# Hybrid block: differential attention, mLSTM heads and a gated feed-forward layer

A Trainium2 kernel in raw Bass, and a series of changes to it. Each change is traced through the code, then its result is given.

The sync engine streams the weights in chunks of 128 by 1024 through the four slots of `w_raw`. ScalarE rounds each chunk to float32r in `w_hi`, VectorE writes the remainder to `w_lo`, and the PE accumulates three products per tile (high by low, low by high, high by high) in the PSUM banks `acc` and `aux`. The transposed input `xt` arrives in parts and is split in the same way into `act_hi` and `act_lo`, while `small_work` fits norms, gates, attention and mLSTM steps between the chunks. The feed-forward layer adds its two last column passes into `res`, which is then stored to the output. All order between engines comes from explicit semaphores, among them `raw_landed`, `hi_done`, `lo_done`, `chunk_used`, `x_lo_done`, `bank_done`, `out_ready` and `out_stored`.

## The inputs

The reference program's inputs, by name, type and shape:

~~~text
x: float32 [1, 256, 2048]
norm1_w: float32 [1, 2048]
w_in: float32 [1, 2048, 6152]
conv_w: float32 [1, 4, 1024]
conv_b: float32 [1, 1024]
i_bias: float32 [1, 4]
f_bias: float32 [1, 4]
m_norm_w: float32 [1, 4, 256]
q_norm_w: float32 [1, 128]
k_norm_w: float32 [1, 128]
lambda_q1: float32 [1, 128]
lambda_k1: float32 [1, 128]
lambda_q2: float32 [1, 128]
lambda_k2: float32 [1, 128]
a_norm_w: float32 [1, 4, 256]
w_out: float32 [1, 2048, 2048]
norm2_w: float32 [1, 2048]
w_gate: float32 [1, 2048, 5632]
w_up: float32 [1, 2048, 5632]
w_down: float32 [1, 5632, 2048]
~~~

## The kernel

This version passes the check below. Parts that the changes do not touch are left out, as marked.

~~~python
import math
from contextlib import ExitStack
import numpy as np
import concourse.bass as bass
from concourse import mybir
F32 = mybir.dt.float32
F32R = mybir.dt.float32r
ALU = mybir.AluOpType
ACT = mybir.ActivationFunctionType
AX = mybir.AxisListType
P = 128
SEQ = 256
TT = SEQ // P
D = 2048
KT = D // P
D_FF = 5632
KF = D_FF // P
NG = 512
CH = 2 * NG
HEADS = 4
DQK = 128
DV = 256
CONV_W = 4
EPS = 1e-6
NEG = -1e30
LAM_INIT = 0.8 - 0.6 * math.exp(-0.3 * 0)
SCALE = DQK ** -0.5
RAW = 4
SPLIT = 4
WARM = 8
C_MQK, C_MV, C_MO, C_IF = 0, 1024, 2048, 3072
C_AQ, C_AK, C_AV = 3080, 4104, 5128
G_AQ, G_AK, G_AV, G_MQ, G_MK, G_MV, G_MO = 0, 2, 4, 6, 7, 8, 10
IN_COLS = [C_AQ + NG * g for g in range(6)] + [NG * g for g in range(6)]
IF_W = 16
GC = KT // 2
IN_CHUNKS = len(IN_COLS) * GC
OUT0 = IN_CHUNKS
OUT_GROUPS = D // NG
FF0 = OUT0 + OUT_GROUPS * GC
FF_SLICES = D_FF // NG
FF_CHUNKS = 2 * GC
DOWN0 = FF0 + FF_SLICES * FF_CHUNKS
CHUNKS = DOWN0 + 2 * KF
R_N1, R_N2, R_MN, R_AN, R_CW, R_CB, R_QN, R_KN, R_LAM = 0, 16, 32, 40, 48, 80, 88, 89, 90
N_PAR = 94
AT_GATES, AT_GATE_TURN, AT_ROWS, AT_COLS = 10, 14, 18, 28
AT_SCORE = [39 + 5 * h for h in range(HEADS)]
AT_PT = [p + 4 for p in AT_SCORE]
AT_PV = [p + 5 for p in AT_SCORE]
AT_Y = [p + 7 for p in AT_SCORE]
AT_CONV = [GC * (G_MQ + 1) + 7, GC * (G_MK + 1) + 7]
AT_MS = [73 + 4 * h for h in range(HEADS)]
AT_MPV = [p + 4 for p in AT_MS]
AT_MY = [94, 99]
LAG = 3
def hybrid_block_kernel(nc, x, x_turned, params, gate_bias, gate_w, weights, out):
    ctx = ExitStack()
    with ctx:
        def sb(name, shape, dt=F32, stack=ctx, parts=P):
            return stack.enter_context(nc.sbuf_tensor(name, [parts] + shape, dt))
        def sem(name):
            return ctx.enter_context(nc.semaphore(name))
# ... lines 64 to 159 left out
        sb("hid_pad", [1024], F32, ff)
        hid_lo = sb("hid_lo", [KF, SEQ], F32R, ff)
        ff.close()
        acc = [ctx.enter_context(nc.psum_tensor(f"acc{i}", [P, NG], F32)) for i in range(4)]
        aux = [ctx.enter_context(nc.psum_tensor(f"aux{i}", [P, NG], F32)) for i in range(4)]
        first_landed = sem("first_landed")
        first_hi = sem("first_hi")
        first_lo = sem("first_lo")
        warm_ready = sem("warm_ready")
        raw_landed = [sem(f"raw_landed{s}") for s in range(RAW)]
        hi_done = sem("hi_done")
        lo_done = sem("lo_done")
        chunk_used = sem("chunk_used")
        acc_free = sem("acc_free")
        x_landed = [sem(f"x_landed{b}") for b in range(4)]
        xt_landed = [sem(f"xt_landed{b}") for b in range(5)]
        par_landed = sem("par_landed")
        wif_landed = sem("wif_landed")
        bias_landed = sem("bias_landed")
        zeroed = sem("zeroed")
        const_ready = sem("const_ready")
        ident_ready = sem("ident_ready")
        x_hi_done = sem("x_hi_done")
        x_lo_done = sem("x_lo_done")
        gate_sums_ready = sem("gate_sums_ready")
        gates_summed = sem("gates_summed")
        turned = sem("turned")
        scaled_ready = sem("scaled_ready")
        turn_hi = sem("turn_hi")
        turn_lo = sem("turn_lo")
        x_squared = sem("x_squared")
# ... lines 191 to 244 left out
        x1_root = sem("x1_root")
        r2_ready = sem("r2_ready")
        gate_act = sem("gate_act")
        hid_ready = sem("hid_ready")
        hid_turned = sem("hid_turned")
        hid_hi_done = sem("hid_hi_done")
        hid_lo_done = sem("hid_lo_done")
        bank_done = sem("bank_done")
        out_ready = sem("out_ready")
        out_stored = sem("out_stored")
        act_step = sem("act_step")
        dve_step = sem("dve_step")
        w_t = weights.rearrange("c p n -> p c n")
        x_t = x[0].rearrange("(t p) n -> p t n", p=P)
        out_t = out[0].rearrange("(t p) n -> p t n", p=P)
        xt_parts = (slice(0, 2), slice(2, 4), slice(4, 8), slice(8, 12), slice(12, 16))
        block = ctx.enter_context(nc.Block())
        @block.sync
        def _(sp):
            def load(n, slot):
                sp.dma_start(w_raw[:, slot:slot + 1, :], w_t[:, n, :]).then_inc(raw_landed[slot], 16)
            sp.dma_start(xt[:, xt_parts[0], :], x_turned[:, xt_parts[0], :]).then_inc(xt_landed[0], 16)
            sp.dma_start(w_raw[:, 0:1, 0:NG], w_t[:, 0:1, 0:NG]).then_inc(first_landed, 16)
            sp.dma_start(w_raw[:, 0:1, NG:CH], w_t[:, 0:1, NG:CH]).then_inc(raw_landed[0], 16)
            for n in range(1, 8):
                if n < 5:
                    sp.dma_start(xt[:, xt_parts[n], :], x_turned[:, xt_parts[n], :]).then_inc(xt_landed[n], 16)
                if n >= RAW:
                    c = slice(NG * (n - RAW), NG * (n - RAW + 1))
                    sp.dma_start(res[:, :, c], x_t[:, :, c]).then_inc(x_landed[n - RAW], 16)
                    sp.wait_ge(lo_done, n - (RAW - 1))
                load(slice(n, n + 1), n % RAW)
            with sp.Fori(2, CHUNKS // RAW) as i:
                for k in range(RAW):
                    sp.wait_ge(lo_done, i * RAW + (k - (RAW - 1)))
                    load(bass.ds(i * RAW + k, 1), k)
            for j in range(8):
                col, t = NG * (j // 2), j % 2
                sp.wait_ge(out_ready, j + 1)
                sp.dma_start(out_t[:, t, col:col + NG], res[:, t, col:col + NG]).then_inc(out_stored, 16)
            sp.wait_ge(out_stored, 16 * 8)
        @block.gpsimd
        def _(pool):
            pool.memset(ident[:], 0.0).then_inc(zeroed, 1)
            pool.wait_ge(zeroed, 1)
            pool.affine_select(out=ident[:], in_=ident[:], compare_op=ALU.not_equal, fill=1.0, base=0,
                               pattern=[[-1, P]], channel_multiplier=1).then_inc(ident_ready, 1)
            pool.memset(causal[:], 0.0).then_inc(zeroed, 1)
            pool.memset(chunk_mask[:], 0.0).then_inc(zeroed, 1)
            pool.memset(select[:], 0.0).then_inc(zeroed, 1)
            pool.memset(ones[:], 1.0).then_inc(const_ready, 1)
            pool.memset(zero_row[:], 0.0).then_inc(const_ready, 1)
            pool.memset(mv[:, :, :, DV:DV + 1], 1.0).then_inc(const_ready, 1)
            pool.memset(eps, EPS).then_inc(const_ready, 1)
            pool.memset(one_col, 1.0).then_inc(const_ready, 1)
            pool.wait_ge(zeroed, 4)
            pool.affine_select(out=causal[:, 0:P], in_=causal[:, 0:P], compare_op=ALU.is_ge, fill=NEG,
                               base=0, pattern=[[1, P]], channel_multiplier=-1).then_inc(const_ready, 1)
            pool.affine_select(out=chunk_mask[:], in_=chunk_mask[:], compare_op=ALU.is_ge, fill=NEG,
                               base=-64, pattern=[[0, 2], [0, 64]], channel_multiplier=1).then_inc(const_ready, 1)
            pool.affine_select(out=select[:], in_=select[:], compare_op=ALU.not_equal, fill=1.0, base=0,
                               pattern=[[-1, HEADS], [0, P]], channel_multiplier=1).then_inc(const_ready, 1)
            pool.memset(w_if_parts[:, KT * IF_W:].bitcast(F32), 0.0).then_inc(const_ready, 1)
            pool.dma_start(w_if[:], gate_w).then_inc(wif_landed, 16)
            pool.dma_start(bias_if[:], gate_bias).then_inc(bias_landed, 16)
        CONSTS = 9
        parts = (slice(0, P), slice(P, P + SEQ))
        def wif_half(j):
            return w_if_parts[:, 0:KT * IF_W].rearrange("p (k c) -> p k c", k=KT)[:, :, 8 * j:8 * j + 8]
        @block.tensor
        def _(pe):
            def chunk(n, slot, banks, kts, width, hi, lo, first, last, by_bank=False, is_first=False):
                pe.wait_ge(*((first_lo, 1) if is_first else (lo_done, n + 1)))
                for j in range(width):
                    for kk, k in enumerate(kts):
                        if is_first and kk:
                            pe.wait_ge(x_lo_done, 2)
                            pe.wait_ge(lo_done, 1)
                        cols = slice(NG * (kk * width + j), NG * (kk * width + j + 1))
                        for t in range(TT):
                            tok = slice(P * t, P * (t + 1))
                            bank = banks[t][j]
                            pe.matmul(bank[:], hi[:, k, tok], w_lo[:, slot, cols],
                                      start=first and kk == 0, stop=False)
                            pe.matmul(bank[:], lo[:, k, tok], w_hi[:, slot, cols], start=False, stop=False)
                            mm = pe.matmul(bank[:], hi[:, k, tok], w_hi[:, slot, cols], start=False,
                                           stop=last and kk == len(kts) - 1)
                            if by_bank:
                                mm.then_inc(bank_done, 1)
                if not by_bank:
                    mm.then_inc(chunk_used, 1)
            def turn(src, banks, done):
                for t in range(TT):
                    for b in range(4):
                        mm = pe.transpose(banks[t][:, P * b:P * (b + 1)], src[:, t, P * b:P * (b + 1)], ident[:])
                    mm.then_inc(done, 1)
            def gates():
                pe.wait_ge(wif_lo, 1)
                pe.wait_ge(const_ready, CONSTS)
                pe.wait_ge(x_lo_done, KT)
                for k in range(KT):
                    w = w_if_parts[:, IF_W * k:IF_W * k + P]
                    pe.matmul(aux[2][:, 0:SEQ], w, act_hi[:, k, :], start=(k == 0), stop=False)
                    pe.matmul(aux[2][:, 0:SEQ], w, act_lo[:, k, :], start=False, stop=(k == KT - 1))
                pe.matmul(aux[2][:, 288:290], ones[:], lam_prod, start=True, stop=True).then_inc(gates_summed, 1)
            def turn_gates():
                pe.wait_ge(gate_sums_ready, 1)
                for t in range(TT):
                    mm = pe.transpose(aux[2][:, SEQ + IF_W * t:SEQ + IF_W * (t + 1)],
                                      gate_sums[:, P * t:P * (t + 1)], ident[0:IF_W, 0:IF_W])
                mm.then_inc(gates_done, 1)
            def gate_rows():
                pe.wait_ge(gates_read, 1)
                for j in range(2):
                    for t in range(TT):
                        mm = pe.transpose(aux[3][0:HEADS, SEQ * j + P * t:SEQ * j + P * (t + 1)],
                                          gate_cols[:, t, HEADS * j:HEADS * (j + 1)], ident[:])
                mm.then_inc(rows_turned, 1)
            def gate_columns():
                pe.wait_ge(rows_ready, 1)
                pe.wait_ge(lam_read, 1)
                for j, row in enumerate((a_row, neg_m)):
                    for t in range(TT):
                        o = 8 * j + 4 * t
                        mm = pe.transpose(aux[2][:, o:o + 4], row[:, P * t:P * (t + 1)], ident[0:4, 0:4])
                mm.then_inc(cols_turned, 1)
            def scores(h):
                if h == 0:
                    pe.wait_ge(qk_out, 8)
                else:
                    pe.wait_ge(exped, h)
                for c in range(2):
                    b = 2 * h + c
                    pe.matmul(aux[1][:, P * c:P * (c + 1)], aq[:, b, 0:P], ak[:, b, 0:P], start=True, stop=True)
                    mm = pe.matmul(aux[0][:, SEQ * c:SEQ * (c + 1)], aq[:, b, P:SEQ], ak[:, b, :],
                                   start=True, stop=True)
                mm.then_inc(scored, 1)
            def turn_mat(h):
                pe.wait_ge(mat_ready, h + 1)
                if h:
                    pe.wait_ge(mat_out, h)
                for b in range(3):
                    mm = pe.transpose(aux[2][:, P * b:P * (b + 1)], a_mat[:, P * b:P * (b + 1)], ident[:])
                mm.then_inc(mat_turned, 1)
            def attend(h):
                pe.wait_ge(mat_out, h + 1)
                pe.wait_ge(av_ready, 2 * (h // 2 + 1))
                if h:
                    pe.wait_ge(y_mul, h)
                v = slice(DV * h, DV * (h + 1))
                pe.matmul(aux[3][:, 0:DV], a_turn[:, 0:P], av[:, 0, v], start=True, stop=True)
                pe.matmul(aux[3][:, DV:2 * DV], a_turn[:, P:2 * P], av[:, 0, v], start=True, stop=False)
                pe.matmul(aux[3][:, DV:2 * DV], a_turn[:, 2 * P:3 * P], av[:, 1, v],
                          start=False, stop=True).then_inc(pv_done, 1)
            def turn_y(h):
                pe.wait_ge(y_scaled, h + 1)
                for b in range(2):
                    for t in range(TT):
                        mm = pe.transpose(aux[3][:, SEQ * b + P * t:SEQ * b + P * (t + 1)],
                                          stage[:, t, P * b:P * (b + 1)], ident[:])
                mm.then_inc(y_turned, 1)
            def turn_mqk(j):
                pe.wait_ge(stage_ready, 10 + 2 * j)
                if j == 0:
                    pe.wait_ge(exped, HEADS)
                else:
                    pe.wait_ge(conv_done, j)
                for b in range(HEADS):
                    for t in range(TT):
                        o = SEQ * (b % 2) + P * t
                        mm = pe.transpose(aux[b // 2][:, o:o + P], stage[:, t, P * b:P * (b + 1)], ident[:])
                mm.then_inc(m_turned, 1)
            def lstm_scores(h):
                if h == 0:
                    pe.wait_ge(silu_done, 2)
                else:
                    pe.wait_ge(mw_ready, h)
                pe.matmul(aux[0][:, 0:SEQ], mk[:, h, 0:P], mq[:, h, :], start=True, stop=True)
                pe.matmul(aux[0][:, SEQ:SEQ + P], mk[:, h, P:SEQ], mq[:, h, P:SEQ], start=True, stop=True)
                pe.matmul(aux[1][:, 0:SEQ], select[:, h, :], neg_run[:], start=True,
                          stop=True).then_inc(m_scored, 1)
            def lstm_attend(h):
                pe.wait_ge(mw_ready, h + 1)
                pe.wait_ge(mv_ready, 2 * (h // 2 + 1))
                if h == 0:
                    pe.wait_ge(y_mul, HEADS)
                else:
                    pe.wait_ge(mnum_read, 2 * h)
                    pe.wait_ge(msq_done, h)
                pe.matmul(aux[2][:, 0:DV + 1], m_w[:, 0:P], mv[:, 0, h, :], start=True, stop=True)
                pe.matmul(aux[3][:, 0:DV + 1], m_w[:, P:2 * P], mv[:, 0, h, :], start=True, stop=False)
                pe.matmul(aux[3][:, 0:DV + 1], m_w[:, 2 * P:3 * P], mv[:, 1, h, :], start=False,
                          stop=True).then_inc(mpv_done, 1)
# ... lines 438 to 440 left out
            for n in range(IN_CHUNKS):
# ... lines 442 to 444 left out
                if g == 0:
                    pe.wait_ge(x_lo_done, 2 * c + 2 if n else 1)
                banks = acc[2 * (g % 2):2 * (g % 2) + 2]
                chunk(n, n % SPLIT, [[b] for b in banks], (2 * c, 2 * c + 1), 1, act_hi, act_lo,
# ... lines 449 to 481 left out
            for n in range(OUT0, FF0):
                g, c = divmod(n - OUT0, GC)
                if c == 0:
                    if g < 2:
                        pe.wait_ge(acc_free, len(IN_COLS) - 1 + g)
                    else:
                        pe.wait_ge(x1_ready, 2 * (g - 1))
# ... lines 489 to 503 left out
            def ff_slice(i, first):
                n = i * FF_CHUNKS + FF0
                for c in range(FF_CHUNKS):
# ... lines 507 to 520 left out
                    if c == LAG and first:
                        pe.wait_ge(x1_ready, 8)
                        pe.wait_ge(turn_lo, 10)
                        turn(res[:, :, NG * 3:NG * 4], aux[0:2], turned)
                    if c == LAG and not first:
                        turn_hidden(i)
            def turn_hidden(i):
                pe.wait_ge(hid_ready, i * 2)
                pe.wait_ge(hid_lo_done, i * 2 - 2)
                turn(stage, aux[0:2], hid_turned)
            ff_slice(0, True)
            pe.wait_ge(turn_lo, 12)
            with pe.Fori(1, FF_SLICES) as i:
                ff_slice(i, False)
            for p in range(2):
                banks = [[[acc[0], aux[2]], [acc[1], aux[3]]], [[acc[2], aux[0]], [acc[3], aux[1]]]][p]
                for k in range(KF):
                    if p == 0 and k == 0:
# ... lines 539 to 541 left out
                    if p == 0 and k == KF - 4:
                        pe.wait_ge(hid_lo_done, 2 * FF_SLICES)
                    chunk(DOWN0 + p * KF + k, k % SPLIT, banks, (k,), 2, hid_hi, hid_lo,
                          k == 0, k == KF - 1, p == 1 and k == KF - 1)
                    if p == 0 and k == LAG:
                        turn_hidden(FF_SLICES)
        @block.scalar
        def _(act):
            steps = [0]
            def then(ins):
                steps[0] += 1
                ins.then_inc(act_step, 1)
                act.wait_ge(act_step, steps[0])
            def split_hi(n, slot):
                act.wait_ge(raw_landed[slot], 16 * (n // RAW + 1))
                if n >= SPLIT:
                    act.wait_ge(chunk_used, n - (SPLIT - 1))
                act.activation(w_hi[:, slot, :], w_raw[:, slot, :], ACT.Copy).then_inc(hi_done, 1)
            def split_hi_from(start, ahead, c):
                act.wait_ge(raw_landed[c % RAW], ahead * (16 // RAW) + 16 * ((start + c) // RAW + 1))
                act.wait_ge(chunk_used, ahead + (start + c - (SPLIT - 1)))
                act.activation(w_hi[:, c % SPLIT, :], w_raw[:, c % RAW, :], ACT.Copy).then_inc(hi_done, 1)
            def turned_hi(dst, j, t):
                act.wait_ge(scaled_ready, j)
                act.activation(dst, scaled[:, t, :].rearrange("p (k s) -> p k s", k=4),
                               ACT.Copy).then_inc(turn_hi, 1)
            act.dma_start(par[:], params).then_inc(par_landed, 16)
            def x_hi(b):
                act.wait_ge(xt_landed[b], 16)
                for k in range(xt_parts[b].start, xt_parts[b].stop):
                    act.activation(act_hi[:, k, :], xt[:, k, :], ACT.Copy,
                                   scale=par[:, R_N1 + k:R_N1 + k + 1]).then_inc(x_hi_done, 1)
            def x_squares(b):
                act.wait_ge(x_landed[b], 16)
                for t in range(TT):
                    if b:
                        act.wait_ge(x_squared, 2 * b - 1 + t)
                    act.activation(gated[:, t, :], res[:, t, NG * b:NG * (b + 1)], ACT.Square,
                                   accum_out=ss_x[:, t, b:b + 1]).then_inc(x_squared, 1)
            def small_work(n):
                g, c = n // GC, n % GC
                if n < 4:
                    x_hi(n + 1)
                if n in (4, 5, 6, 7):
                    x_squares(n - 4)
                if n == 8:
                    act.wait_ge(x_tot, 1)
                    act.wait_ge(const_ready, CONSTS)
                    act.activation(root, tot, ACT.Sqrt, bias=eps, scale=1.0 / D).then_inc(x_root, 1)
                if n == 9:
                    act.wait_ge(wif_landed, 16)
                    act.activation(wif_half(0), w_if[:], ACT.Copy).then_inc(wif_hi, 1)
                if 1 <= g <= 4 and c == LAG - 1:
                    act.wait_ge(chunk_used, g * GC)
                    banks = acc[2 * ((g - 1) % 2):2 * ((g - 1) % 2) + 2]
                    for t in range(TT):
                        act.activation(gated[:, t, :], banks[t][:], ACT.Square).then_inc(squared, 1)
                if 1 <= g <= 4 and c == LAG:
                    act.wait_ge(qk_var, g)
                    act.activation(qk_root, qk_v, ACT.Sqrt, bias=eps).then_inc(qk_rooted, 1)
                if 1 <= g <= 4 and c == 2 * LAG:
                    dst, w = (aq, R_QN) if g <= 2 else (ak, R_KN)
                    b = 4 * ((g - 1) % 2)
                    for t in range(TT):
# ... lines 606 to 609 left out
                if 5 <= g <= 10 and c == LAG - 1:
                    act.wait_ge(chunk_used, g * GC)
                    banks = acc[2 * ((g - 1) % 2):2 * ((g - 1) % 2) + 2]
                    for t in range(TT):
                        if g - 1 < G_MQ:
                            o = NG * (g - 1 - G_AV)
                            dst, src, done = av[:, t, o:o + NG], banks[t][:], av_ready
                        elif g - 1 < G_MV:
                            dst, src, done = stage[:, t, :], banks[t][:], stage_ready
                            act.wait_ge(y_turned, 3 if g - 1 == G_MQ else 4)
                        else:
                            o = 2 * (g - 1 - G_MV)
                            dst = mv[:, t, o:o + 2, 0:DV]
                            src, done = banks[t][:].rearrange("p (h d) -> p h d", h=2), mv_ready
                        act.activation(dst, src, ACT.Copy, scale=r1[:, t:t + 1]).then_inc(done, 1)
                if n == AT_GATE_TURN + LAG:
# ... lines 626 to 683 left out
                if n in (AT_CONV[0] + 2, AT_CONV[1] + 2):
                    j = int(n > AT_CONV[0] + 2)
                    act.wait_ge(conv_done, j + 1)
                    act.activation((mk if j else mq)[:], conv[:], ACT.Silu).then_inc(silu_done, 1)
                for h in range(HEADS):
                    if n == AT_MS[h] + LAG + 1:
# ... lines 690 to 718 left out
            def x1_squares(g):
                act.wait_ge(x1_ready, 2 * g + 2)
                for t in range(TT):
                    s = act.activation(gated[:, t, :], res[:, t, NG * g:NG * (g + 1)], ACT.Square,
                                       accum_out=ss_x1[:, t, g:g + 1])
                s.then_inc(x1_squared, 1)
            def x1_hi(g):
                for t in range(TT):
                    turned_hi(act_hi[:, 4 * g:4 * g + 4, P * t:P * (t + 1)], 5 + 2 * g + t, t)
            def hidden_hi(i):
                for t in range(TT):
                    act.wait_ge(hid_turned, i * 2 + (t - 1))
                    act.activation(hid_hi[:, bass.ds(i * 4 - 4, 4), P * t:P * (t + 1)],
                                   aux[t][:].rearrange("p (k s) -> p k s", k=4), ACT.Copy).then_inc(hid_hi_done, 1)
            def gate(i, first):
                act.wait_ge(chunk_used, i * FF_CHUNKS + (FF0 + GC))
                if not first:
                    act.wait_ge(hid_ready, i * 2)
                for t in range(TT):
                    act.activation(gated[:, t, :], acc[t][:], ACT.Silu, scale=r2[:, t:t + 1]).then_inc(gate_act, 1)
            act.wait_ge(warm_ready, 1)
            act.activation(gated[:, 0, 0:1], stage[:, 0, 0:1], ACT.Copy)
            act.wait_ge(par_landed, 16)
            act.wait_ge(xt_landed[0], 16)
            for k in range(2):
                act.activation(act_hi[:, k, :], xt[:, k, :], ACT.Copy,
                               scale=par[:, R_N1 + k:R_N1 + k + 1]).then_inc(x_hi_done, 1)
                if k == 0:
                    act.wait_ge(first_landed, 16)
                    act.activation(w_hi[:, 0, 0:NG], w_raw[:, 0, 0:NG], ACT.Copy).then_inc(first_hi, 1)
                else:
                    act.wait_ge(raw_landed[0], 16)
                    act.activation(w_hi[:, 0, NG:CH], w_raw[:, 0, NG:CH], ACT.Copy).then_inc(hi_done, 1)
            for n in range(FF0):
                if n:
# ... lines 754 to 759 left out
            def ff_slice(i, first):
                for c in range(FF_CHUNKS):
# ... lines 762 to 764 left out
                    if c == 2 * LAG and first:
                        x1_hi(3)
                        act.wait_ge(x1_tot, 1)
                        act.activation(root, tot, ACT.Sqrt, bias=eps, scale=1.0 / D).then_inc(x1_root, 1)
                    if c == 2 * LAG and not first:
                        hidden_hi(i)
                    if c == GC + LAG - 1:
                        if first:
                            act.wait_ge(r2_ready, 1)
                        gate(i, first)
            ff_slice(0, True)
            with act.Fori(1, FF_SLICES) as i:
                ff_slice(i, False)
            for c in range(2 * SPLIT):
                split_hi(DOWN0 + c, c % SPLIT)
                if c == 2 * LAG:
                    hidden_hi(FF_SLICES)
            with act.Fori(2, 2 * KF // SPLIT) as i:
                for c in range(SPLIT):
                    split_hi_from(DOWN0, i * SPLIT, c)
        @block.vector
        def _(dve):
            steps = [0]
            def then(*instructions):
                for ins in instructions:
                    steps[0] += 1
                    ins.then_inc(dve_step, 1)
                dve.wait_ge(dve_step, steps[0])
            def split_lo(n, slot):
                dve.wait_ge(hi_done, n + 1)
                dve.tensor_tensor(w_lo[:, slot, :], w_raw[:, slot, :], w_hi[:, slot, :].bitcast(F32),
                                  ALU.subtract).then_inc(lo_done, 1)
            counts = {"turns": 0}
            def weighted(banks, w):
                if counts["turns"]:
                    dve.wait_ge(turn_lo, counts["turns"])
                for t in range(TT):
                    dve.wait_ge(turned, counts["turns"] + t + 1)
                    weights = par[:, w:w + 4].unsqueeze(2).to_broadcast([P, 4, P])
                    dve.tensor_tensor(scaled[:, t, :].rearrange("p (k s) -> p k s", k=4),
                                      banks[t][:].rearrange("p (k s) -> p k s", k=4), weights,
                                      ALU.mult).then_inc(scaled_ready, 1)
            def weighted_lo(hi, lo):
                for t in range(TT):
                    counts["turns"] += 1
                    dve.wait_ge(turn_hi, counts["turns"])
                    tok = slice(P * t, P * (t + 1))
                    dve.tensor_tensor(lo[:, :, tok], scaled[:, t, :].rearrange("p (k s) -> p k s", k=4),
                                      hi[:, :, tok].bitcast(F32), ALU.subtract).then_inc(turn_lo, 1)
            def x_lo(b):
                for k in range(xt_parts[b].start, xt_parts[b].stop):
                    dve.wait_ge(x_hi_done, k + 1)
                    dve.scalar_tensor_tensor(out=act_lo[:, k, :], in0=xt[:, k, :], scalar=par[:, R_N1 + k:R_N1 + k + 1],
                                             in1=act_hi[:, k, :].bitcast(F32), op0=ALU.mult,
                                             op1=ALU.subtract).then_inc(x_lo_done, 1)
            def small_work(n):
                g, c = n // GC, n % GC
                if n < 4:
                    x_lo(n + 1)
                if n == 8:
                    dve.wait_ge(x_squared, 8)
                    dve.tensor_reduce(tot, ss_x, AX.X, ALU.add).then_inc(x_tot, 1)
                    dve.wait_ge(x_root, 1)
                    then(dve.reciprocal(r1, root))
                    dve.scalar_tensor_tensor(out=r1sq, in0=r1, scalar=1.0 / DQK, in1=r1, op0=ALU.mult,
                                             op1=ALU.mult).then_inc(r1_ready, 1)
                if n == 9:
                    dve.wait_ge(wif_hi, 1)
                    dve.tensor_tensor(wif_half(1), w_if[:], wif_half(0).bitcast(F32), ALU.subtract)
                    dve.tensor_tensor(lam_prod, par[:, R_LAM:R_LAM + 2], par[:, R_LAM + 2:R_LAM + 4],
                                      ALU.mult).then_inc(wif_lo, 1)
                if 1 <= g <= 4 and c == LAG - 1:
                    for t in range(TT):
                        dve.wait_ge(squared, 2 * (g - 1) + t + 1)
                        then(dve.tensor_reduce(qk_ss[:, 4 * t:4 * t + 4],
                                               gated[:, t, :].rearrange("p (h d) -> p h d", h=4), AX.X, ALU.add))
                    dve.wait_ge(r1_ready, 1)
                    for t in range(TT):
# ... lines 843 to 845 left out
                if 1 <= g <= 4 and c == LAG + 1:
                    dve.wait_ge(qk_rooted, g)
                    then(dve.reciprocal(qk_f, qk_root))
                    then(dve.tensor_tensor(qk_n, qk_f, qk_f, ALU.mult))
                    then(dve.scalar_tensor_tensor(out=qk_n, in0=qk_v, scalar=EPS, in1=qk_n, op0=ALU.add,
                                                  op1=ALU.mult))
                    then(dve.tensor_scalar(qk_n, qk_n, -0.5, 1.5, ALU.mult, ALU.add))
                    then(*[dve.scalar_tensor_tensor(out=qk_f[:, 4 * t:4 * t + 4], in0=qk_f[:, 4 * t:4 * t + 4],
                                                    scalar=r1[:, t:t + 1], in1=qk_n[:, 4 * t:4 * t + 4],
                                                    op0=ALU.mult, op1=ALU.mult) for t in range(TT)])
                    banks = acc[2 * ((g - 1) % 2):2 * ((g - 1) % 2) + 2]
                    if g >= 2:
                        dve.wait_ge(qk_turned, 2 * (g - 1))
                    for t in range(TT):
                        f = qk_f[:, 4 * t:4 * t + 4].unsqueeze(2).to_broadcast([P, 4, P])
                        dve.tensor_tensor(stage[:, t, :].rearrange("p (h d) -> p h d", h=4),
                                          banks[t][:].rearrange("p (h d) -> p h d", h=4), f,
                                          ALU.mult).then_inc(stage_ready, 1)
                if n == AT_GATES + LAG:
                    dve.wait_ge(gates_summed, 1)
                    dve.tensor_copy(gate_sums[:], aux[2][0:IF_W, 0:SEQ]).then_inc(gate_sums_ready, 1)
                if n == AT_GATE_TURN + LAG:
# ... lines 868 to 871 left out
                    for t in range(TT):
                        s = dve.scalar_tensor_tensor(out=gate_cols[:, t, :], in0=aux[2][:, o[t] + 8:o[t] + 16],
                                                     scalar=r1[:, t:t + 1], in1=gate_part[:, t, :],
                                                     op0=ALU.mult, op1=ALU.add)
                    s.then_inc(gates_read, 1)
                    dve.wait_ge(lam_exped, 1)
                    dve.scalar_tensor_tensor(out=neg_lam, in0=lam_exp[:, 1:2], scalar=-LAM_INIT,
                                             in1=lam_exp[:, 0:1], op0=ALU.add, op1=ALU.subtract
                                             ).then_inc(lam_read, 1)
                if n == AT_ROWS + LAG:
# ... lines 882 to 956 left out
                for h in range(HEADS):
                    if n == AT_MS[h] + LAG:
                        dve.wait_ge(m_scored, h + 1)
                        dve.tensor_tensor(m_arg[:, 0:SEQ], aux[1][:, 0:SEQ], causal[:], ALU.add)
                        dve.tensor_tensor(m_arg[:, SEQ:SEQ + P], aux[1][:, P:SEQ], causal[:, 0:P],
                                          ALU.add).then_inc(m_masked, 1)
                    if n == AT_MS[h] + LAG + 1:
                        dve.wait_ge(m_exped, h + 1)
# ... lines 965 to 1005 left out
            def free_group(n):
                g, c = n // GC, n % GC
                if 1 <= g <= len(IN_COLS) and c == LAG + 2:
                    last = {G_AQ: (stage_ready, 2), G_AQ + 1: (stage_ready, 4), G_AK: (stage_ready, 6),
                            G_AK + 1: (stage_ready, 8), G_AV: (av_ready, 2), G_AV + 1: (av_ready, 4),
                            G_MQ: (stage_ready, 10), G_MK: (stage_ready, 12), G_MV: (mv_ready, 2),
                            G_MV + 1: (mv_ready, 4), G_MO: (sig_done, 2), G_MO + 1: (sig_done, 4)}[g - 1]
                    dve.wait_ge(*last)
                    dve.sem_inc(acc_free, 1)
            def x1_group(g):
                dve.wait_ge(chunk_used, OUT0 + (g + 1) * GC)
                for t in range(TT):
                    r = res[:, t, NG * g:NG * (g + 1)]
                    dve.tensor_tensor(r, r, acc[2 * (g % 2) + t][:], ALU.add).then_inc(x1_ready, 1)
            def x1_block(g):
                weighted(aux[0:2], R_N2 + 4 * g)
                weighted_lo(act_hi[:, 4 * g:4 * g + 4, :], act_lo[:, 4 * g:4 * g + 4, :])
            def hidden(i):
                dve.wait_ge(chunk_used, i * FF_CHUNKS + FF0)
                dve.wait_ge(gate_act, i * 2)
                for t in range(TT):
                    dve.scalar_tensor_tensor(out=stage[:, t, :], in0=acc[2 + t][:], scalar=r2[:, t:t + 1],
                                             in1=gated[:, t, :], op0=ALU.mult, op1=ALU.mult).then_inc(hid_ready, 1)
            def hidden_lo(i):
                for t in range(TT):
                    dve.wait_ge(hid_hi_done, i * 2 + (t - 1))
                    ks, tok = bass.ds(i * 4 - 4, 4), slice(P * t, P * (t + 1))
                    dve.tensor_tensor(hid_lo[:, ks, tok], aux[t][:].rearrange("p (k s) -> p k s", k=4),
                                      hid_hi[:, ks, tok].bitcast(F32), ALU.subtract).then_inc(hid_lo_done, 1)
            for n in range(FF0):
                if n == 0:
                    dve.memset(stage[:, 0, 0:SEQ], 0.0).then_inc(warm_ready, 1)
                    dve.wait_ge(par_landed, 16)
                    for k in range(2):
                        dve.wait_ge(x_hi_done, k + 1)
                        dve.scalar_tensor_tensor(out=act_lo[:, k, :], in0=xt[:, k, :],
                                                 scalar=par[:, R_N1 + k:R_N1 + k + 1],
                                                 in1=act_hi[:, k, :].bitcast(F32), op0=ALU.mult,
                                                 op1=ALU.subtract).then_inc(x_lo_done, 1)
                        half = slice(NG * k, NG * (k + 1))
                        dve.wait_ge(*((first_hi, 1) if k == 0 else (hi_done, 1)))
                        dve.tensor_tensor(w_lo[:, 0, half], w_raw[:, 0, half], w_hi[:, 0, half].bitcast(F32),
                                          ALU.subtract).then_inc(first_lo if k == 0 else lo_done, 1)
                else:
                    split_lo(n, n % SPLIT)
                small_work(n)
# ... lines 1052 to 1056 left out
            def ff_slice(i, first):
                for c in range(FF_CHUNKS):
# ... lines 1059 to 1061 left out
                    if first and c == 2 * LAG:
                        x1_block(3)
                        dve.wait_ge(x1_squared, 4)
                        dve.tensor_reduce(tot, ss_x1, AX.X, ALU.add).then_inc(x1_tot, 1)
                        dve.wait_ge(x1_root, 1)
                        dve.reciprocal(r2, root).then_inc(r2_ready, 1)
                        dve.wait_ge(r2_ready, 1)
                    if not first and c == LAG - 1:
                        hidden(i)
                    if not first and c == 2 * LAG:
                        hidden_lo(i)
            ff_slice(0, True)
            with dve.Fori(1, FF_SLICES) as i:
                ff_slice(i, False)
            def output(p):
                banks = [[acc[0], acc[1], aux[2], aux[3]], [acc[2], acc[3], aux[0], aux[1]]][p]
                for j in range(4):
                    if p:
                        dve.wait_ge(bank_done, j + 1)
                    else:
                        dve.wait_ge(chunk_used, DOWN0 + KF)
                    col, t = CH * p + NG * (j // 2), j % 2
                    r = res[:, t, col:col + NG]
                    dve.tensor_tensor(r, r, banks[j][:], ALU.add).then_inc(out_ready, 1)
            for c in range(2 * SPLIT):
                split_lo(DOWN0 + c, c % SPLIT)
                if c == LAG - 1:
                    hidden(FF_SLICES)
                if c == 2 * LAG:
                    hidden_lo(FF_SLICES)
            with dve.Fori(2, KF // SPLIT) as i:
                for c in range(SPLIT):
                    split_lo(i * SPLIT + (DOWN0 + c), c)
# ... lines 1095 to 1101 left out
            output(1)
def _chunks(w, cols, k0=0):
    groups = [np.roll(w[:, c:c + NG].reshape(GC, 2, P, NG), -(k0 // 2), axis=0) for c in cols]
    return np.stack(groups).transpose(0, 1, 3, 2, 4).reshape(-1, P, CH)
def kernel(**inputs):
    import concourse.bacc as bacc
# ... lines 1108 to 1125 left out
    }
    nc = bacc.Bacc("TRN2", target_bir_lowering=False, num_devices=1)
    arrays, args = {}, []
    for name, v in data.items():
        v = np.ascontiguousarray(v)
        arrays[f"in_{name}"] = v
        args.append(nc.dram_tensor(f"in_{name}", v.shape, mybir.dt.from_np(v.dtype), kind="ExternalInput").ap())
    args.append(nc.dram_tensor("out_0", (1, SEQ, D), F32, kind="ExternalOutput").ap())
    hybrid_block_kernel(nc, *args)
    r = run_bass_kernel_spmd(nc, [arrays], core_ids=[0])
    return r.results[0]["out_0"]
~~~

## The check

Each version is built for the chip and then run in the instruction-level simulator with its race detector on. The run must end, and the outputs must be finite and agree with the reference within bounds. A version can fail by a data race (a PSUM bank conflict among them), a semaphore race, a deadlock, NaN or inf, wrong values, a read of memory that it has not written, or a refusal by the build. The simulator fills memory that was never written with NaN and refuses most reads of bytes that still belong to an earlier tile.

## Change 1, to the kernel above

~~~diff
--- before.py
+++ after.py
@@ -172,7 +172,7 @@
         chunk_used = sem("chunk_used")
         acc_free = sem("acc_free")
         x_landed = [sem(f"x_landed{b}") for b in range(4)]
-        xt_landed = [sem(f"xt_landed{b}") for b in range(5)]
+        xt_landed = [sem(f"xt_landed{b}") for b in range(6)]
         par_landed = sem("par_landed")
         wif_landed = sem("wif_landed")
         bias_landed = sem("bias_landed")
@@ -257,7 +257,7 @@
         w_t = weights.rearrange("c p n -> p c n")
         x_t = x[0].rearrange("(t p) n -> p t n", p=P)
         out_t = out[0].rearrange("(t p) n -> p t n", p=P)
-        xt_parts = (slice(0, 2), slice(2, 4), slice(4, 8), slice(8, 12), slice(12, 16))
+        xt_parts = [slice(k, k + 2) for k in range(0, 8, 2)] + [slice(8, 12), slice(12, 16)]
         block = ctx.enter_context(nc.Block())
         @block.sync
         def _(sp):
@@ -267,7 +267,7 @@
             sp.dma_start(w_raw[:, 0:1, 0:NG], w_t[:, 0:1, 0:NG]).then_inc(first_landed, 16)
             sp.dma_start(w_raw[:, 0:1, NG:CH], w_t[:, 0:1, NG:CH]).then_inc(raw_landed[0], 16)
             for n in range(1, 8):
-                if n < 5:
+                if n < 6:
                     sp.dma_start(xt[:, xt_parts[n], :], x_turned[:, xt_parts[n], :]).then_inc(xt_landed[n], 16)
                 if n >= RAW:
                     c = slice(NG * (n - RAW), NG * (n - RAW + 1))
@@ -280,9 +280,10 @@
                     load(bass.ds(i * RAW + k, 1), k)
             for j in range(8):
                 col, t = NG * (j // 2), j % 2
+                end = col + (NG if j < 7 else NG // 2)
                 sp.wait_ge(out_ready, j + 1)
-                sp.dma_start(out_t[:, t, col:col + NG], res[:, t, col:col + NG]).then_inc(out_stored, 16)
-            sp.wait_ge(out_stored, 16 * 8)
+                sp.dma_start(out_t[:, t, col:end], res[:, t, col:end]).then_inc(out_stored, 16)
+            sp.wait_ge(out_stored, 16 * 9)
         @block.gpsimd
         def _(pool):
             pool.memset(ident[:], 0.0).then_inc(zeroed, 1)
@@ -305,6 +306,7 @@
             pool.affine_select(out=select[:], in_=select[:], compare_op=ALU.not_equal, fill=1.0, base=0,
                                pattern=[[-1, HEADS], [0, P]], channel_multiplier=1).then_inc(const_ready, 1)
             pool.memset(w_if_parts[:, KT * IF_W:].bitcast(F32), 0.0).then_inc(const_ready, 1)
+            pool.wait_ge(xt_landed[3], 16)
             pool.dma_start(w_if[:], gate_w).then_inc(wif_landed, 16)
             pool.dma_start(bias_if[:], gate_bias).then_inc(bias_landed, 16)
         CONSTS = 9
@@ -580,7 +582,7 @@
                                    accum_out=ss_x[:, t, b:b + 1]).then_inc(x_squared, 1)
             def small_work(n):
                 g, c = n // GC, n % GC
-                if n < 4:
+                if n < 5:
                     x_hi(n + 1)
                 if n in (4, 5, 6, 7):
                     x_squares(n - 4)
@@ -782,6 +784,8 @@
             with act.Fori(2, 2 * KF // SPLIT) as i:
                 for c in range(SPLIT):
                     split_hi_from(DOWN0, i * SPLIT, c)
+            act.wait_ge(out_ready, 8)
+            act.dma_start(out_t[:, 1, D - NG // 2:D], res[:, 1, D - NG // 2:D]).then_inc(out_stored, 16)
         @block.vector
         def _(dve):
             steps = [0]
@@ -819,7 +823,7 @@
                                              op1=ALU.subtract).then_inc(x_lo_done, 1)
             def small_work(n):
                 g, c = n // GC, n % GC
-                if n < 4:
+                if n < 5:
                     x_lo(n + 1)
                 if n == 8:
                     dve.wait_ge(x_squared, 8)
~~~

The change loads `xt` in six parts instead of five, makes the `w_if` load wait on `xt_landed[3]`, and moves half of the last output store to the scalar engine's queue. Two things are to be checked: whether each `xt` part is loaded and split in time for the PE's waits on `x_lo_done`, and whether the nine stores cover the output once and bring `out_stored` to `16 * 9`.

`xt_parts` holds slices of 2, 2, 2, 2, 4 and 4 blocks, 16 in all. The sync engine loads part 0 before its loop and parts 1 to 5 under `if n < 6:`. Part 5 stands behind one wait, for `lo_done` 1, and of the loads the steps up to that count use only part 0, chunk 0 and `par`. Part 3 is issued before any wait, so `pool.wait_ge(xt_landed[3], 16)` is met.

With `if n < 5:` passes 0 to 4 split parts 1 to 5, and `x_lo_done` runs through 2, 4, 6, 8, 12 and 16. Chunks 1 to 7 of group 0 wait for `2 * c + 2`, which is 4 to 16, and `gates` waits for 16. Every count is reached.

The sync stores for `j` 0 to 6 write 512 columns each, and `j` = 7 writes columns 1536 to 1791 of `t` = 1. ScalarE writes 1792 to 2047 after `act.wait_ge(out_ready, 8)`, which covers the last add. The nine regions are disjoint and complete, and nine times 16 is the 144 of `16 * 9`.

Verdict: it passes the check.

Result: the version passed the check.

## Change 2, to the kernel above

~~~diff
--- before.py
+++ after.py
@@ -782,6 +782,8 @@
             with act.Fori(2, 2 * KF // SPLIT) as i:
                 for c in range(SPLIT):
                     split_hi_from(DOWN0, i * SPLIT, c)
+            act.wait_ge(out_ready, 8)
+            act.dma_start(out_t[:, 1, D - NG // 2:D], res[:, 1, D - NG // 2:D]).then_inc(out_stored, 16)
         @block.vector
         def _(dve):
             steps = [0]
~~~

The change adds, at the end of the scalar engine's stream, a store of the last `NG // 2` output columns that increments `out_stored`. Two things are to be checked: whether the bytes of `out_t` that this store writes are free of any unordered write by the sync engine's stores, and whether the sync engine's wait for `16 * 8` on `out_stored` still means that every store has landed.

The sync store for `j` = 7 has `col` = 1536 and `t` = 1, so it writes `out_t` columns 1536 to 2047 after `sp.wait_ge(out_ready, j + 1)`. The added store writes columns 1792 to 2047 of the same `t` after `act.wait_ge(out_ready, 8)`. The eighth `out_ready` releases both, on two queues, and neither waits for the other's completion. The Trainium skill's page "DMA: Bandwidth & Descriptors" names the completion semaphore as the ordering an author has between DMAs. These 256 columns therefore have two unordered writers, a data race. Both copy the same bytes of `res`, so on a chip the overlap alone would leave right values.

Nine stores now add 144 to `out_stored`, while the sync engine waits for 128. Increments of the added store can stand in for a sync store still in flight, so the wait no longer covers every store. This second fault comes later: the seven other stores give only 112, so the wait passes only after an overlapping store has begun to complete.

Verdict: it fails with a data race.

Result: the version failed with a data race.

~~~text
RaceCondition: Single-core race (core 0)
WRITE(out_0) without proper synchronization with prior op WRITE(out_0) that updates out_stored to 128, but this WRITE only waited on out_stored >= 0. Both are SDMA packets (numbered per (queue, engine) ring, over the whole run, in the order their producers registered them): prior is packets on HWDGE queue of SP (qSPDynamicHW) engines 0,1,2,3,4,5,6,7,8,9,10,11,12,13,14,15 (#409 on engine 0); current is packets on HWDGE queue of Activation (qActDynamicHW) engines 0,1,2,3,4,5,6,7,8,9,10,11,12,13,14,15 (#1 on engine 0): different DMA queues, and nothing but a waited semaphore orders packets across [cut]
[cut]
~~~

## Change 3, on top of change 1

This one passes the check and is taken as given; a later change starts from it.

~~~diff
--- before.py
+++ after.py
@@ -315,6 +315,14 @@
             return w_if_parts[:, 0:KT * IF_W].rearrange("p (k c) -> p k c", k=KT)[:, :, 8 * j:8 * j + 8]
         @block.tensor
         def _(pe):
+            def last_tile(bank, k, tok, hi, lo, slot, cols):
+                for h in range(2):
+                    part = slice(NG // 2 * h, NG // 2 * (h + 1))
+                    c = slice(cols.start + part.start, cols.start + part.stop)
+                    pe.matmul(bank[:, part], hi[:, k, tok], w_lo[:, slot, c], start=False, stop=False)
+                    pe.matmul(bank[:, part], lo[:, k, tok], w_hi[:, slot, c], start=False, stop=False)
+                    pe.matmul(bank[:, part], hi[:, k, tok], w_hi[:, slot, c], start=False,
+                              stop=h == 1).then_inc(bank_done, 1)
             def chunk(n, slot, banks, kts, width, hi, lo, first, last, by_bank=False, is_first=False):
                 pe.wait_ge(*((first_lo, 1) if is_first else (lo_done, n + 1)))
                 for j in range(width):
~~~

## Change 4, to the kernel above

~~~diff
--- before.py
+++ after.py
@@ -257,7 +257,7 @@
         w_t = weights.rearrange("c p n -> p c n")
         x_t = x[0].rearrange("(t p) n -> p t n", p=P)
         out_t = out[0].rearrange("(t p) n -> p t n", p=P)
-        xt_parts = (slice(0, 2), slice(2, 4), slice(4, 8), slice(8, 12), slice(12, 16))
+        xt_parts = [slice(k, k + 2) for k in range(0, 8, 2)] + [slice(8, 12), slice(12, 16)]
         block = ctx.enter_context(nc.Block())
         @block.sync
         def _(sp):
~~~

The change divides `xt_parts` into six slices instead of five and leaves the loops and semaphores that use them as they are. Two things are to be checked: whether the sync engine's loads cover all `KT` blocks of `xt`, and whether the `x_hi` and `x_lo` calls bring `x_lo_done` to every count that the PE waits for.

`xt_parts` now holds slices of 2, 2, 2, 2, 4 and 4 blocks. The sync engine loads part 0 before its loop and parts 1 to 4 under `if n < 5:`, which covers blocks 0 to 11. Blocks 12 to 15 are never loaded. No line waits for their load, because `small_work` calls `x_hi(n + 1)` and `x_lo(n + 1)` only for `n < 4`, so this gap stops nothing by itself.

VectorE adds one to `x_lo_done` per block: 2 for part 0, then 2, 2, 2 and 4 for parts 1 to 4, which is 12. Before chunk 6 the PE waits for `2 * c + 2`, which is 14, and no further `x_lo` call exists.

The PE has finished chunks 0 to 5, so `chunk_used` is 6. `split_hi` of chunk 10 needs `chunk_used` 7, which leaves `hi_done` at 10. `split_lo` of chunk 10 needs `hi_done` 11, which leaves `lo_done` at 10. The sync engine needs `lo_done` 11 before it loads chunk 14. Every engine in the weight pipeline waits, directly or through another, on the PE's missing count.

Verdict: it deadlocks.

Result: the version deadlocked.

~~~text
DeadlockException: Deadlock detected!
simulate(): machine quiescent with 10 timeline(s) still parked — deadlock:
  The program has branches, so an instruction said to be still to come may never run.
  Core 0: PE is stuck at I-262 (EventSemaphore, just before kernel.py:327): x_lo_done (Sem128) is 12 and must be >= 14. Everything found on this core that adds to it has run; DVE I-4757 (TensorScalarPtr, kernel.py:817) is the last in program order.
  Core 0: PL is stuck at I-5695 (EventSemaphore, just after kernel.py:309): barrier_Pool_Activation_PE_DVE_SP_gather (Sem96) is 0 and must be >= 4. SP I-5692 (Drain, just after kernel.py:284) would add 1, but comes 15 instructions after I-5700, where SP is stuck; 3 more instructions would add to it.
[cut]
~~~

## Change 5, on top of change 3

~~~diff
--- before.py
+++ after.py
@@ -278,12 +278,12 @@
                 for k in range(RAW):
                     sp.wait_ge(lo_done, i * RAW + (k - (RAW - 1)))
                     load(bass.ds(i * RAW + k, 1), k)
-            for j in range(8):
-                col, t = NG * (j // 2), j % 2
-                end = col + (NG if j < 7 else NG // 2)
+            stores = [(j % 2, NG * (j // 2), NG) for j in range(7)]
+            stores += [(1, D - NG, NG // 2), (1, D - NG // 2, NG // 2)]
+            for j, (t, col, width) in enumerate(stores):
                 sp.wait_ge(out_ready, j + 1)
-                sp.dma_start(out_t[:, t, col:end], res[:, t, col:end]).then_inc(out_stored, 16)
-            sp.wait_ge(out_stored, 16 * 9)
+                sp.dma_start(out_t[:, t, col:col + width], res[:, t, col:col + width]).then_inc(out_stored, 16)
+            sp.wait_ge(out_stored, 16 * len(stores))
         @block.gpsimd
         def _(pool):
             pool.memset(ident[:], 0.0).then_inc(zeroed, 1)
@@ -334,12 +334,15 @@
                         for t in range(TT):
                             tok = slice(P * t, P * (t + 1))
                             bank = banks[t][j]
+                            if by_bank and j == width - 1 and t == TT - 1:
+                                last_tile(bank, k, tok, hi, lo, slot, cols)
+                                continue
                             pe.matmul(bank[:], hi[:, k, tok], w_lo[:, slot, cols],
                                       start=first and kk == 0, stop=False)
                             pe.matmul(bank[:], lo[:, k, tok], w_hi[:, slot, cols], start=False, stop=False)
                             mm = pe.matmul(bank[:], hi[:, k, tok], w_hi[:, slot, cols], start=False,
                                            stop=last and kk == len(kts) - 1)
-                            if by_bank:
+                            if by_bank and not (j == width - 1 and t == TT - 1):
                                 mm.then_inc(bank_done, 1)
                 if not by_bank:
                     mm.then_inc(chunk_used, 1)
@@ -792,8 +795,6 @@
             with act.Fori(2, 2 * KF // SPLIT) as i:
                 for c in range(SPLIT):
                     split_hi_from(DOWN0, i * SPLIT, c)
-            act.wait_ge(out_ready, 8)
-            act.dma_start(out_t[:, 1, D - NG // 2:D], res[:, 1, D - NG // 2:D]).then_inc(out_stored, 16)
         @block.vector
         def _(dve):
             steps = [0]
@@ -1088,6 +1089,13 @@
             def output(p):
                 banks = [[acc[0], acc[1], aux[2], aux[3]], [acc[2], acc[3], aux[0], aux[1]]][p]
                 for j in range(4):
+                    if p and j == 3:
+                        for h in range(2):
+                            part = slice(NG // 2 * h, NG // 2 * (h + 1))
+                            r = res[:, 1, D - NG + part.start:D - NG + part.stop]
+                            dve.wait_ge(bank_done, 4 + h)
+                            dve.tensor_tensor(r, r, banks[3][:, part], ALU.add).then_inc(out_ready, 1)
+                        return
                     if p:
                         dve.wait_ge(bank_done, j + 1)
                     else:
~~~

The change computes, adds and stores the last output tile in two column halves through `last_tile`, with all nine stores on the sync engine. Two things are to be checked: whether the counts of `bank_done` and `out_ready` match each half's finished data, and whether the vector engine's read of the first half of `aux[1]` is safe beside the PE's writes to the second.

In the last chunk the PE takes `j` 0 and 1 and, within each, `t` 0 and 1. The first three tiles give `bank_done` 1 to 3, and `last_tile` gives 4 and 5 after its two halves. `output(1)` waits for 1, 2, 3, then `4 + h`. `out_ready` gets 4 from `output(0)`, 3 full tiles and 2 halves, which is 9. The nine entries of `stores` wait for 1 to 9 in that order. Matmuls complete in program order, so each count stands for finished data.

The tile for `t` = 1, `j` = 1 lies in `aux[1]`, which is `[P, NG]` in F32: 2048 bytes per partition, one whole bank. At `bank_done` 4 VectorE reads columns 0 to 255 on 128 partitions. The PE goes straight on to the three matmuls of `h` = 1, which write columns 256 to 511 of that bank; no wait holds them until the read is over.

The Trainium skill's page "PSUM — Partial Sum Buffer" states that two engines collide on a shared bank and quadrant even at disjoint columns. The read and the second half's writes are unordered, and a chip can return corrupted data.

Verdict: it fails with a data race.

Result: the version failed with a data race.

~~~text
PsumBankConflict: PSUM bank conflict (core 0): DVE READ(aux1) and the earlier PE WRITE(aux1) both use PSUM bank 5, partitions 0-31, and nothing orders them: the earlier instruction is PE instruction #5022 and engine DVE is only synchronized with PE instructions through #5019. Two engines may not access one 2048-byte PSUM bank within the same 32-partition quadrant at the same time, reads included and whether or not their bytes overlap (here partitions 0-127 on PE and 0-127 on DVE): the bank is one single-ported RAM per partition and the hardware does not arbitrate. On trn2 the NEFF runs to completion and NRT reports TRAINIUM_NC_ERROR_TYPE_PSUM_COLLISION (NRT_EXEC_COMPLETED_WITH_ERR, code 1004), a colliding read can return corrupted data and a colliding Activation or DVE write is mostly dropped; measured for every pairing of a PE write, an Activation read or write and a DVE read or write in one block, clean across quadrants and across banks. Order the two with a semaphore wait, or put them on different banks. (neuron-cc's scheduler fences such pairs, in a pass concourse does not run; Tile serializes the accesses to each PSUM bank.)
[cut]
~~~

## Change 6, to the kernel above

~~~diff
--- before.py
+++ after.py
@@ -172,7 +172,7 @@
         chunk_used = sem("chunk_used")
         acc_free = sem("acc_free")
         x_landed = [sem(f"x_landed{b}") for b in range(4)]
-        xt_landed = [sem(f"xt_landed{b}") for b in range(5)]
+        xt_landed = [sem(f"xt_landed{b}") for b in range(6)]
         par_landed = sem("par_landed")
         wif_landed = sem("wif_landed")
         bias_landed = sem("bias_landed")
@@ -257,7 +257,7 @@
         w_t = weights.rearrange("c p n -> p c n")
         x_t = x[0].rearrange("(t p) n -> p t n", p=P)
         out_t = out[0].rearrange("(t p) n -> p t n", p=P)
-        xt_parts = (slice(0, 2), slice(2, 4), slice(4, 8), slice(8, 12), slice(12, 16))
+        xt_parts = [slice(k, k + 2) for k in range(0, 8, 2)] + [slice(8, 12), slice(12, 16)]
         block = ctx.enter_context(nc.Block())
         @block.sync
         def _(sp):
~~~

The change divides `xt_parts` into six slices and creates a sixth `xt_landed` semaphore, leaving the loops that walk the parts as they are. Two things are to be checked: whether `x_hi` and `x_lo` are called for every part so that `x_lo_done` reaches `KT`, and whether the sync engine issues a load for every slice of `xt_parts`.

Part 0 is split outside `small_work`, and `small_work` calls `x_hi(n + 1)` and `x_lo(n + 1)` under `if n < 4:`, so parts 1 to 4 follow. Parts 0 to 4 have 2, 2, 2, 2 and 4 blocks, and `x_lo_done` ends at 12, short of `KT` = 16. Part 5, blocks 12 to 15, has no call. In group 0 the PE waits for `2 * c + 2` before each chunk after the first: chunk 5 asks for 12 and passes, chunk 6 asks for 14 and parks for good.

The sync engine loads parts 0 to 4, the loop ones under `if n < 5:`, so part 5 is not loaded and the new `xt_landed[5]` stays 0. That second gap parks nobody, since `x_hi(5)` is never called.

With the PE held, `chunk_used` stays at 6. `split_hi` of chunk 10 asks for 7, so `hi_done` stays at 10. `split_lo` of chunk 10 asks for `hi_done` 11, so `lo_done` stays at 10. The sync engine asks for `lo_done` 11 before loading chunk 14. None of these waiting engines can add to `x_lo_done`.

Verdict: it deadlocks.

Result: the version deadlocked.

~~~text
DeadlockException: Deadlock detected!
simulate(): machine quiescent with 10 timeline(s) still parked — deadlock:
  The program has branches, so an instruction said to be still to come may never run.
  Core 0: PE is stuck at I-262 (EventSemaphore, just before kernel.py:327): x_lo_done (Sem129) is 12 and must be >= 14. Everything found on this core that adds to it has run; DVE I-4757 (TensorScalarPtr, kernel.py:817) is the last in program order.
  Core 0: PL is stuck at I-5695 (EventSemaphore, just after kernel.py:309): barrier_Pool_Activation_PE_DVE_SP_gather (Sem96) is 0 and must be >= 4. SP I-5692 (Drain, just after kernel.py:284) would add 1, but comes 15 instructions after I-5700, where SP is stuck; 3 more instructions would add to it.
[cut]
~~~
